# A change to a kernel

A Trainium2 kernel in Tile. Each change is traced through the code before it is run; then its result is given, and at the end why.

## The inputs

From the reference program:

~~~python
D_MODEL = 1024
BATCH = 1
SEQ = 2048
DEPTH = 1
DEC_BATCH = 8
DEC_SEQ = 16
PAST_LEN = 2048
CHUNK = 64
HEAD_DIM = 64
ATTN_WIDTH = D_MODEL // 2
N_Q_HEADS = ATTN_WIDTH // HEAD_DIM
N_KV_HEADS = 2
GROUP = N_Q_HEADS // N_KV_HEADS
KV_WIDTH = N_KV_HEADS * HEAD_DIM
WINDOW = 128
WINDOW_CHUNKS = WINDOW // CHUNK
CONV_CH = D_MODEL - ATTN_WIDTH
CONV_KERNEL = 31
D_FF = 4 * D_MODEL
PLE_DIM = 256
EPS = 1e-6
SPLITS = [ATTN_WIDTH, ATTN_WIDTH + KV_WIDTH, ATTN_WIDTH + 2 * KV_WIDTH, ATTN_WIDTH + 2 * KV_WIDTH + CONV_CH]
IN_WIDTH = ATTN_WIDTH + 2 * KV_WIDTH + 2 * CONV_CH
kernel_name = "hymba_swa_sink_conformer_stream_step"
_drawn_inputs = setup_inputs
def setup_inputs(seed: int = 0) -> dict:
    key = jax.random.key(seed)
    ks = jax.random.split(key, 32)
    f32 = jnp.float32
    def nrm(k, shape, scale):
        return jax.random.normal(k, shape, f32) * scale
    def gain(k, shape):
        return 1.0 + 0.05 * jax.random.normal(k, shape, f32)
    cache_rows = min(WINDOW, PAST_LEN)
    return {
        'x_prompt': nrm(ks[0], (BATCH, SEQ, D_MODEL), 1.0),
        'x_sample': nrm(ks[1], (DEC_BATCH, DEC_SEQ, D_MODEL), 1.0),
        'p_prompt': nrm(ks[2], (DEPTH, BATCH, SEQ, PLE_DIM), 1.0),
        'p_sample': nrm(ks[3], (DEPTH, DEC_BATCH, DEC_SEQ, PLE_DIM), 1.0),
        'cache_k': nrm(ks[4], (DEPTH, DEC_BATCH, cache_rows, N_KV_HEADS, HEAD_DIM), 1.0),
        'cache_v': nrm(ks[5], (DEPTH, DEC_BATCH, cache_rows, N_KV_HEADS, HEAD_DIM), 1.0),
        'state_conv': nrm(ks[6], (DEPTH, DEC_BATCH, CONV_KERNEL - 1, CONV_CH), 0.5),
        'norm_mix': gain(ks[7], (DEPTH, D_MODEL)),
        'w_in': nrm(ks[8], (DEPTH, D_MODEL, IN_WIDTH), D_MODEL ** -0.5),
        'sinks': nrm(ks[9], (DEPTH, N_Q_HEADS), 0.5),
        'conv_w': nrm(ks[10], (DEPTH, CONV_KERNEL, CONV_CH), CONV_KERNEL ** -0.5),
        'conv_b': nrm(ks[11], (DEPTH, CONV_CH), 0.02),
        'ln_g': gain(ks[12], (DEPTH, CONV_CH)),
        'ln_b': nrm(ks[13], (DEPTH, CONV_CH), 0.02),
        'attn_out_g': gain(ks[14], (DEPTH, ATTN_WIDTH)),
        'conv_out_g': gain(ks[15], (DEPTH, CONV_CH)),
        'w_out': nrm(ks[16], (DEPTH, D_MODEL, D_MODEL), D_MODEL ** -0.5),
        'norm_ffn': gain(ks[17], (DEPTH, D_MODEL)),
        'w_up': nrm(ks[18], (DEPTH, D_MODEL, D_FF), D_MODEL ** -0.5),
        'w_down': nrm(ks[19], (DEPTH, D_FF, D_MODEL), D_FF ** -0.5),
        'norm_ple': gain(ks[20], (DEPTH, D_MODEL)),
        'w_ple_gate': nrm(ks[21], (DEPTH, D_MODEL, D_MODEL), D_MODEL ** -0.5),
        'w_ple': nrm(ks[22], (DEPTH, PLE_DIM, D_MODEL), PLE_DIM ** -0.5),
        'final_norm': gain(ks[23], (D_MODEL,)),
    }
def setup_inputs(seed=0):
    import zlib
    import numpy as np
    out = dict(_drawn_inputs(seed))
    spreads = {}
    factors = {'sinks': 8.0, 'ln_b': 5.602, 'norm_ple': 26.329}
    for name, (base, spread) in spreads.items():
        noise = np.random.default_rng([zlib.crc32(name.encode()), seed]).standard_normal(out[name].shape)
        drawn = base * np.exp(spread * noise) if base else spread * noise
        out[name] = __import__('jax').numpy.asarray(drawn.astype(out[name].dtype))
    for name, factor in factors.items():
        out[name] = (out[name] * factor).astype(out[name].dtype)
    return out
~~~

## The kernel

This version passes the check below.

~~~python
from contextlib import ExitStack, contextmanager
import concourse.bass as bass
import concourse.tile as tile
from concourse import mybir
from concourse.bass_utils import run_bass_kernel_spmd
from concourse.masks import make_identity
F32 = mybir.dt.float32
F32R = mybir.dt.float32r
AF = mybir.ActivationFunctionType
ALU = mybir.AluOpType
AX = mybir.AxisListType
PSUM = bass.MemoryType.PSUM
DRAM = bass.MemoryType.DRAM
P = 128
D = 1024
KD = D // P
SEQ = 2048
NPT = SEQ // P
NT = NPT + 1
DB = 8
DS = 16
CC = 512
KC = 31
HALO = KC - 1
DFF = 4096
NFF = DFF // P
PLE = 256
EPS = 1e-6
ALN = 512
CH = 64
NCHUNK = SEQ // CH
CACHE = 128
SCALE = 0.125
A_BLOCKS = [[0, 1, 2], [3, 4, 5], [6, 7, 8], [9, 10, 11], [12, 13, 14], [15, 16]]
CONV_A = [([0], (3,)), ([1, 2, 3, 4], (2, 3)), ([5, 6, 7, 8], (3,))]
CONV_LATE = [([9, 10, 11, 12], (3,)), ([13, 14, 15, 16], (3,))]
A_STEPS = {1: 4, 2: 4, 3: 3, 4: 3}
B_STEPS = (2, 1)
LATE_C = 1
BEHIND = 300
B_BLOCKS = [[0, 1, 2]] + [[1 + 2 * i, 2 + 2 * i] for i in range(1, NPT // 2)]
F_BLOCKS = [[1, 2, 3, 4], [5, 6, 7, 8], [9, 10, 11, 12], [13, 14, 15], [16, 0]]
FB = 4
GRP = 4
NW, RAW, XNB = 8, 3, 4
UPB = 3
EARLY = 7
PRE, PREO = 3000, 600
NRM, NRM2 = "avaa", "vavp"
TAILC, TAILP = 26, 28
@contextmanager
def later(tc, by):
    tc.cur_priority += by
    yield
    tc.cur_priority -= by
def hymba_layer(tc, a):
    nc = tc.nc
    ctx = ExitStack()
    with ctx:
        build(ctx, tc, nc, a)
def build(ctx, tc, nc, a):
    def col(t):
        return t * P
    def y_rows(t):
        if t == 0:
            return a["y_sample"]
        return a["y_prompt"][(t - 1) * P:t * P, :]
    dram = ctx.enter_context(tc.tile_pool(name="dram", bufs=1, space=DRAM))
    H = dram.tile([P, KD, 2, NT * P], F32, name="H")
    M = [dram.tile([P, 8, P], F32, name=f"M{t}") for t in range(NT)]
    X1 = [dram.tile([P, D], F32, name=f"X1_{t}") for t in range(NT)]
    X2 = [dram.tile([P, D], F32, name=f"X2_{t}") for t in range(NT)]
    const = ctx.enter_context(tc.tile_pool(name="const", bufs=1))
    ident = const.tile([P, P], F32, name="ident")
    make_identity(nc, ident)
    mhalf = const.tile([P, 2], F32, name="mhalf")
    nc.vector.memset(mhalf, -0.5)
    ones = const.tile([P, 2], F32, name="ones")
    nc.vector.memset(ones, 1.0)
    def rstd(out, ss, inv, w=1):
        e = nc.gpsimd
        e.tensor_scalar(out, ss, inv, EPS, ALU.mult, ALU.add)
        e.tensor_tensor(out, out, mhalf[:, 0:w], ALU.pow)
    rs1 = const.tile([P, NT], F32, name="rs1")
    vec = const.tile([P, 173], F32, name="vec")
    g_mix, g_b = vec[:, 0:8], vec[:, 8:12]
    g_attn, g_conv, g_ffn, g_ple = vec[:, 20:24], vec[:, 24:28], vec[:, 28:36], vec[:, 36:44]
    sinkp, sinks = vec[:, 44:48], vec[:, 48:49]
    cw = vec[:, 49:173].rearrange("p (j c) -> p j c", c=4)
    lnr = const.tile([P, 2, CC], F32, name="lnr")
    ors = const.tile([P, NT, 2], F32, name="ors")
    nsink = const.tile([P, 5], F32, name="nsink")
    nsinkp, nsinks = nsink[:, 0:4], nsink[:, 4:5]
    def pool(stack, name, bufs=2, side="left", space=None):
        kw = dict(space=space) if space is not None else dict(side=side)
        return stack.enter_context(tc.tile_pool(name=name, bufs=bufs, reuse_waits="tile", **kw))
    def split(hi, lo, src, eng=None):
        nc.scalar.copy(hi, src)
        (eng or nc.gpsimd).tensor_tensor(lo, src, hi.bitcast(F32), ALU.subtract)
    wpool = pool(ctx, "wpool", NW)
    def weight(src, scale=None, lo_eng=None):
        raw = wpool.tile([P, D], F32, name="raw", bufs=RAW, align_bytes=ALN)
        nc.sync.dma_start(raw, src)
        w = wpool.tile([P, 2, D], F32R, name="w", align_bytes=ALN)
        if scale is None:
            split(w[:, 0], w[:, 1], raw, lo_eng)
        else:
            nc.scalar.activation(w[:, 0], raw, AF.Copy, scale=scale)
            nc.vector.scalar_tensor_tensor(w[:, 1], raw, scale, w[:, 0].bitcast(F32), ALU.mult, ALU.subtract)
        return w
    cpool = pool(ctx, "cpool")
    psc = pool(ctx, "psc", 1, space=PSUM)
    mix = ExitStack()
    upool = pool(mix, "upool", 1)
    U = [(upool if i < 2 else cpool).tile([P, 4, HALO + 512], F32, name=f"U{i}", bufs=1) for i in range(4)]
    US = upool.tile([P, 4, DB, HALO + DS], F32, name="US", bufs=1)
    nc.gpsimd.memset(U[0][:, :, 0:HALO], 0.0)
    def conv_post(accs, off, t):
        tp = psc.tile([P, CC], F32, name="c")
        for cb in range(4):
            nc.tensor.transpose(tp[:, cb * P:(cb + 1) * P], accs[cb][:, off:off + P], ident)
        st = cpool.tile([P, 6], F32, name="st")
        mv = cpool.tile([P, 2], F32, name="mv")
        nc.vector.bn_stats(st, tp)
        nc.vector.bn_aggr(mv, st)
        rs = cpool.tile([P, 1], F32, name="lrs")
        rstd(rs, mv[:, 1:2], 1.0)
        nc.vector.scalar_tensor_tensor(tp, tp, mv[:, 0:1], lnr[:, 0], ALU.subtract, ALU.mult)
        z = cpool.tile([P, CC], F32, name="z", bufs=1)
        nc.vector.scalar_tensor_tensor(z, tp, rs, lnr[:, 1], ALU.mult, ALU.add)
        nc.scalar.activation(tp, z, AF.Tanh)
        nc.vector.scalar_tensor_tensor(z, tp, 1.0, z, ALU.add, ALU.mult)
        ss = cpool.tile([P, 1], F32, name="lss")
        nc.scalar.activation(tp, z, AF.Square, accum_out=ss)
        rstd(ors[:, t, 1:2], ss, 1.0 / CC)
        zt = psc.tile([P, CC], F32, name="c")
        for cb in range(4):
            nc.tensor.transpose(zt[:, cb * P:(cb + 1) * P], z[:, cb * P:(cb + 1) * P], ident)
        zc = cpool.tile([P, 4, P], F32, name="zc", tag="z", bufs=1)
        nc.scalar.copy(zc.rearrange("p k n -> p (k n)"), zt)
        nc.sync.dma_start(M[t][:, 4:8, :], zc)
    def conv_steps(tiles, pcb):
        n = len(tiles) * P
        c0 = (tiles[0] - 1) * P
        def shape(x):
            return x[:, 0:n].rearrange("p (b s) -> p b s", b=DB) if tiles[0] == 0 else x[:, 0:n]
        tall = [cpool.tile([P, 512], F32, name="acc", bufs=4) for _ in range(4)]
        accs = [shape(x) for x in tall]
        def view(cb, j):
            if tiles[0] == 0:
                return US[:, cb, :, j:j + DS]
            return U[c0 // 512][:, cb, c0 % 512 + j:c0 % 512 + j + n]
        own = [(cb, j) for cb in range(4) if cb not in pcb for j in range(KC)]
        per = len(own) // KC
        for j in range(KC):
            for cb in pcb:
                w_, acc = cw[:, j, cb:cb + 1], accs[cb]
                if j == 0:
                    nc.gpsimd.tensor_scalar(acc, view(cb, j), w_, g_b[:, cb:cb + 1], ALU.mult, ALU.add)
                else:
                    t = shape(cpool.tile([P, 512], F32, name="tap", align_bytes=ALN))
                    nc.scalar.activation(t, view(cb, j), AF.Copy, scale=w_)
                    nc.gpsimd.tensor_tensor(acc, acc, t, ALU.add)
            for cb, i in own[j * per:(j + 1) * per]:
                w_ = cw[:, i, cb:cb + 1]
                if i == 0:
                    pacc = shape(psc.tile([P, CC], F32, name="c"))
                    nc.vector.tensor_scalar(pacc, view(cb, i), w_, g_b[:, cb:cb + 1], ALU.mult, ALU.add)
                else:
                    nc.vector.scalar_tensor_tensor(accs[cb] if i == KC - 1 else pacc, view(cb, i), w_, pacc,
                                                   ALU.mult, ALU.add)
            yield
        for i, t in enumerate(tiles):
            conv_post(tall, i * P, t)
            yield
    def steps(gen, k, *after):
        with ExitStack() as st:
            st.enter_context(later(tc, BEHIND))
            for i in after:
                st.enter_context(tc.issue_after(i.ins))
            for _ in range(k):
                next(gen, None)
    conv_a = (x for block in CONV_A for x in conv_steps(*block))
    conv_l = (x for block in CONV_LATE for x in conv_steps(*block))
    pa = ExitStack()
    apool = pool(pa, "apool", side="right")
    psa = pool(pa, "psa", space=PSUM)
    xt_q = {}
    def load_x(t):
        xt = apool.tile([P, D], F32, name="xt", bufs=3)
        nc.sync.dma_start(xt, a["x"][t])
        xt_q[t] = xt
    w_ag = [None] * 8
    def load_w_in(i, lo_eng=None):
        return weight(a["w_in"][i].rearrange("p k n -> p (k n)"), 0.5 if 6 <= i < 10 else None, lo_eng)
    def norm_tile(t, first):
        xt = xt_q.pop(t)
        xn = apool.tile([P, D], F32, name="xn", bufs=3)
        ss = apool.tile([P, 1], F32, name="ss", bufs=4)
        nc.scalar.activation(xn, xt, AF.Square, accum_out=ss)
        rs = apool.tile([P, 1], F32, name="rs", bufs=4)
        rstd(rs, ss, 1.0 / D)
        if first:
            nc.vector.tensor_scalar(xn, xt, rs, None, ALU.mult)
        else:
            nc.scalar.activation(xn, xt, AF.Copy, scale=rs)
        return xn
    def transpose_split(dst, xns, gain, ps, tag, bufs):
        n = len(xns) * P
        for k in range(KD):
            tp = ps.tile([P, 512], F32, name=tag, bufs=bufs)
            for i, xn in enumerate(xns):
                nc.tensor.transpose(tp[:, i * P:(i + 1) * P], xn[:, k * P:(k + 1) * P], ident)
            d = dst(k)
            nc.scalar.activation(d[:, 0, 0:n], tp[:, 0:n], AF.Copy, scale=gain[:, k:k + 1])
            nc.vector.scalar_tensor_tensor(d[:, 1, 0:n], tp[:, 0:n], gain[:, k:k + 1],
                                           d[:, 0, 0:n].bitcast(F32), ALU.mult, ALU.subtract)
    def proj(ps, w, act, n):
        i = 0
        for k in range(KD):
            m = act(k)
            for wp, ap_ in ((0, 0), (0, 1), (1, 0)):
                nc.tensor.matmul(ps, w(wp, k), m[:, ap_, 0:n], start=(i == 0), stop=(i == 3 * KD - 1))
                i += 1
    for t in A_BLOCKS[0]:
        load_x(t)
    nc.sync.dma_start(vec, a["vec"])
    xns0 = [norm_tile(t, True) for t in A_BLOCKS[0]]
    w_ag[0] = load_w_in(6)
    w_ag[4] = load_w_in(10, nc.vector)
    nc.sync.dma_start(lnr, a["lnr"].partition_broadcast(P))
    nc.gpsimd.tensor_scalar(lnr, lnr, 0.5, None, ALU.mult)
    nc.vector.tensor_scalar(nsink, vec[:, 44:49], -1.0, None, ALU.mult)
    for bi, tiles in enumerate(A_BLOCKS):
        n = len(tiles) * P
        for t in tiles if bi else ():
            load_x(t)
        xns = [norm_tile(t, False) for t in tiles] if bi else xns0
        hns = [apool.tile([P, 2, 2, 384], F32R, name="hn", bufs=7, align_bytes=ALN) for _ in range(KD // 2)]
        transpose_split(lambda k: hns[k // 2][:, k % 2], xns, g_mix, psa, "tr", 3)
        for k in range(0, KD, 2):
            nc.sync.dma_start(H[:, k:k + 2, :, col(tiles[0]):col(tiles[0]) + n],
                              hns[k // 2][:, :, :, 0:n].bitcast(F32))
        if bi == 0:
            for i in (1, 5, 2, 6, 3, 7):
                w_ag[i] = load_w_in(6 + i)
            usr = apool.tile([P, D], F32, name="xt", bufs=3)[:, 0:960].rearrange("p (c b r) -> p c b r", c=4, b=DB)
            nc.sync.dma_start(usr, a["state_t"])
            for cb in range(4):
                nc.scalar.copy(US[:, cb, :, 0:HALO], usr[:, cb])
        for cb in range(4):
            pa_ = psa.tile([P, 512], F32, name="mm", bufs=4)
            proj(pa_[:, 0:n], lambda wp, k: w_ag[cb][:, wp, k * P:(k + 1) * P], lambda k: hns[k // 2][:, k % 2], n)
            pg_ = psa.tile([P, 512], F32, name="mm", bufs=4)
            proj(pg_[:, 0:n], lambda wp, k: w_ag[4 + cb][:, wp, k * P:(k + 1) * P], lambda k: hns[k // 2][:, k % 2], n)
            th = apool.tile([P, 384], F32, name="tg", bufs=2)
            ta = nc.scalar.activation(th[:, 0:n], pg_[:, 0:n], AF.Tanh, scale=0.5)
            o = 0
            if tiles[0] == 0:
                glu = nc.vector.scalar_tensor_tensor(
                    US[:, cb, :, HALO:HALO + DS], th[:, 0:P].rearrange("p (b s) -> p b s", b=DB), 1.0,
                    pa_[:, 0:P].rearrange("p (b s) -> p b s", b=DB), ALU.add, ALU.mult)
                o = P
            while o < n:
                c0 = col(tiles[0]) + o - P
                w = min(n - o, 512 - c0 % 512)
                ub, c0 = U[c0 // 512], HALO + c0 % 512
                glu = nc.vector.scalar_tensor_tensor(ub[:, cb, c0:c0 + w], th[:, o:o + w], 1.0, pa_[:, o:o + w],
                                               ALU.add, ALU.mult)
                o += w
            steps(conv_a, A_STEPS.get(bi, 0), glu, ta)
        for t in tiles:
            if t in (4, 8, 12):
                nc.gpsimd.tensor_copy(U[t // 4][:, :, 0:HALO], U[t // 4 - 1][:, :, 512:512 + HALO])
    pa.close()
    pb = ExitStack()
    psmp = ExitStack()
    spool = pool(psmp, "spool", 1, side="right")
    kn = spool.tile([P, DB, DS], F32, name="kn")
    qb = spool.tile([P, DB, 2, 4, DS], F32, name="qb")
    vtn = spool.tile([P, P], F32, name="vtn")
    bpool = pool(pb, "bpool", side="right")
    psb = pool(pb, "psb", space=PSUM)
    def load_h(tiles):
        hns = []
        for k in range(KD):
            h = bpool.tile([P, 2, 384], F32R, name="hnb", bufs=8, align_bytes=ALN)
            n = len(tiles) * P
            ld = nc.sync.dma_start(h[:, :, 0:n].bitcast(F32), H[:, k, :, col(tiles[0]):col(tiles[0]) + n])
            hns.append(h)
        return hns, ld
    wq = {}
    with later(tc, -PRE):
        hns0 = load_h(B_BLOCKS[0])
        for i in (4, 5, 0, 1, 2, 3):
            wq[i] = load_w_in(i, nc.vector if i in (4, 0, 2) else None)
    VA = {}
    def softmax(pl, sps, nk, npair, negs, sk):
        mx = pl.tile([P, 4], F32, name="mx")
        g = npair // len(sps)
        for i, s in enumerate(sps):
            nc.vector.tensor_reduce(mx[:, i * g:(i + 1) * g], s, AX.X, ALU.max)
        nm = pl.tile([P, 4], F32, name="nm")
        nc.vector.scalar_tensor_tensor(nm[:, 0:npair], mx[:, 0:npair], -SCALE, negs, ALU.mult, ALU.min)
        pr_ = pl.tile([P, 4, 192], F32, name="pr")
        den = pl.tile([P, 4], F32, name="den")
        for i in range(npair):
            nc.scalar.activation(pr_[:, i, 0:nk], sps[i // g][:, i % g, :], AF.Exp,
                                 bias=nm[:, i:i + 1], scale=SCALE, accum_out=den[:, i:i + 1])
        es = pl.tile([P, 4], F32, name="es")
        nc.vector.tensor_tensor(es[:, 0:npair], nm[:, 0:npair], sk, ALU.add)
        ex = nc.scalar.activation(es[:, 0:npair], es[:, 0:npair], AF.Exp)
        nc.vector.tensor_tensor(den[:, 0:npair], den[:, 0:npair], es[:, 0:npair], ALU.add)
        rc = pl.tile([P, 4], F32, name="rc")
        return pr_, rc, (nc.vector.reciprocal(rc[:, 0:npair], den[:, 0:npair]), ex)
    def chunk_attention(c, qt, qi, kt, mta, moff):
        npv = min(c, 2) * CH
        nk = npv + CH
        k0 = P + qi * CH - npv
        sps = []
        for kv in range(2):
            s = psb.tile([P, 512], F32, name="s")
            sv = s[:, 0:384].rearrange("p (g n) -> p g n", g=2)
            for p in range(2):
                nc.tensor.matmul(sv[:, p, 0:nk],
                                 qt[kv * 64:(kv + 1) * 64, qi, 2 * p:2 * p + 2].rearrange("p j q -> p (j q)"),
                                 kt[kv * 64:(kv + 1) * 64, k0:k0 + nk], start=True, stop=True)
            sps.append(sv[:, :, 0:nk])
        pr_, rc, last = softmax(bpool, sps, nk, 4, nsinkp, sinkp)
        for i in range(4):
            pv, ri = pr_[:, i, 0:nk], rc[:, i:i + 1]
            e_ = (NRM2 if c >= TAILC else NRM)[i]
            if e_ == 'a':
                nc.scalar.activation(pv, pv, AF.Copy, scale=ri)
            else:
                (nc.gpsimd if e_ == 'p' else nc.vector).tensor_scalar(pv, pv, ri, None, ALU.mult)
        pts = []
        if npv:
            t1 = psb.tile([P, 512], F32, name="pt")
            for i in range(4):
                nc.tensor.transpose(t1[0:npv, i * P:(i + 1) * P], pr_[:, i, 0:npv], ident)
            p1 = bpool.tile([P, 4, P], F32, name="p1")
            nc.scalar.copy(p1[0:npv], t1[0:npv, :].rearrange("p (i r) -> p i r", i=4))
            pts.append((p1, VA[c - npv // CH], npv))
        t2 = psb.tile([P, 512], F32, name="pt")
        for i in range(4):
            nc.tensor.transpose(t2[0:CH, i * P:(i + 1) * P], pr_[:, i, npv:nk], ident)
        p2 = bpool.tile([P, 4, P], F32, name="p2")
        (nc.vector.tensor_copy if c >= TAILP else nc.scalar.copy)(p2[0:CH], t2[0:CH, :].rearrange("p (i r) -> p i r", i=4))
        pts.append((p2, VA[c], CH))
        o = psb.tile([P, 512], F32, name="o", bufs=1)
        for j, (pp, va, n) in enumerate(pts):
            for kv in range(2):
                nc.tensor.matmul(o[kv * 64:(kv + 1) * 64, kv * 256:(kv + 1) * 256], va[0:n, kv * 64:(kv + 1) * 64],
                                 pp[0:n, 2 * kv:2 * kv + 2].rearrange("k i r -> k (i r)"),
                                 start=(j == 0), stop=(j == len(pts) - 1))
        for kv in range(2):
            hv = slice(kv * 64, (kv + 1) * 64)
            nc.scalar.copy(mta[hv, :, moff:moff + CH],
                           o[hv, kv * 256:(kv + 1) * 256].rearrange("p (j q) -> p j q", j=4))
        return last
    mts = spool.tile([P, 4, P], F32, name="mts")
    def sample_batch(b):
        vc = bpool.tile([P, P], F32, name="vc")
        nc.sync.dma_start(vc, a["cache_vt"][:, b])
        ks = bpool.tile([P, CACHE + DS], F32, name="ks")
        nc.sync.dma_start(ks[:, 0:CACHE], a["cache_kt"][:, b])
        nc.scalar.copy(ks[:, CACHE:CACHE + DS], kn[:, b])
        tp = psb.tile([P, 512], F32, name="pt")
        nc.tensor.transpose(tp[0:DS, 0:P], vtn[:, b * DS:(b + 1) * DS], ident)
        vn = bpool.tile([P, P], F32, name="vn")
        nc.scalar.copy(vn[0:DS], tp[0:DS, 0:P])
        s = psb.tile([P, 512], F32, name="s")
        nc.tensor.matmul(s[:, 0:CACHE + DS], qb[:, b].rearrange("p v j s -> p (v j s)"), ks, start=True, stop=True)
        pr_, rc, _ = softmax(bpool, [s[:, 0:CACHE + DS].rearrange("p (g n) -> p g n", g=1)], CACHE + DS, 1,
                          nsinks, sinks)
        tp = psb.tile([P, 512], F32, name="pt")
        nc.tensor.transpose(tp[:, 0:P], pr_[:, 0, 0:CACHE], ident)
        nc.tensor.transpose(tp[0:DS, P:2 * P], pr_[:, 0, CACHE:CACHE + DS], ident)
        p1 = bpool.tile([P, 4, P], F32, name="p1")
        nc.scalar.copy(p1[:, 0, :], tp[:, 0:P])
        nc.scalar.copy(p1[0:DS, 1, :], tp[0:DS, P:2 * P])
        o = psb.tile([P, 512], F32, name="o", bufs=1)
        nc.tensor.matmul(o[:, 0:P], p1[:, 0, :], vc, start=True, stop=False)
        nc.tensor.matmul(o[:, 0:P], p1[0:DS, 1, :], vn[0:DS], start=False, stop=True)
        on = bpool.tile([P, P], F32, name="on")
        nc.vector.tensor_scalar(on, o[:, 0:P], rc[:, 0:1], None, ALU.mult)
        ot = psb.tile([P, 512], F32, name="pt")
        nc.tensor.transpose(ot[:, 0:P], on, ident)
        for kv in range(2):
            nc.scalar.copy(
                mts[kv * 64:(kv + 1) * 64, :, b * DS:(b + 1) * DS],
                ot[kv * 64:(kv + 1) * 64, kv * 64:(kv + 1) * 64].rearrange("p (j s) -> p j s", j=4))
    def attn_stat(t, mta):
        sq = psb.tile([P, 512], F32, name="pt").rearrange("p (j n) -> p j n", j=4)
        nc.scalar.activation(sq, mta, AF.Square)
        sr = bpool.tile([P, P], F32, name="sra", bufs=1)
        nc.vector.tensor_reduce(sr, sq.rearrange("p j n -> p n j"), AX.X, ALU.add)
        st = psb.tile([P, 512], F32, name="pt")
        nc.tensor.matmul(st[:, 0:1], sr, ones[:, 0:1], start=True, stop=True)
        nc.vector.tensor_scalar(ors[:, t, 0:1], st[:, 0:1], 1.0 / CC, EPS, ALU.mult, ALU.add)
        nc.gpsimd.tensor_tensor(ors[:, t, 0:1], ors[:, t, 0:1], mhalf[:, 0:1], ALU.pow)
    nc.gpsimd.memset(qb, 0.0)
    for bi, tiles in enumerate(B_BLOCKS):
        n = len(tiles) * P
        hns, ld = load_h(tiles) if bi else hns0
        o = P if tiles[0] == 0 else 0
        pos = col(tiles[0]) + o - P
        qt = bpool.tile([P, 4, 4, CH], F32, name="qt")
        kt_n = bpool.tile([P, P + 256], F32, name="kt")
        vt_n = bpool.tile([P, CH + 256], F32, name="vt")
        if pos:
            nc.scalar.copy(kt_n[:, 0:P], kt[:, 256:256 + P])
            nc.scalar.copy(vt_n[:, 0:CH], vt[:, 256:256 + CH])
        kt, vt = kt_n, vt_n
        for i in (4, 5, 0, 1, 2, 3):
            ps = psb.tile([P, 512], F32, name="mm")
            proj(ps[:, 0:n], lambda wp, k: wq[i][:, wp, k * P:(k + 1) * P], lambda k: hns[k], n)
            src = ps[:, o:n]
            if i < 4:
                dst = qt[:, :, i, :]
                src = src.rearrange("p (c q) -> p c q", q=CH)
            elif i == 4:
                dst = kt[:, P:P + 256]
            else:
                dst = vt[:, CH:CH + 256]
            nc.scalar.copy(dst, src)
            if o:
                src = ps[:, 0:P].rearrange("p (b s) -> p b s", b=DB)
                if i == 4:
                    nc.vector.tensor_copy(kn, src)
                elif i == 5:
                    nc.vector.tensor_copy(vtn, ps[:, 0:P])
                else:
                    for kv in range(2):
                        hf_ = slice(kv * 64, (kv + 1) * 64)
                        nc.vector.tensor_copy(qb[hf_, :, kv, i, :], src[hf_])
        if o:
            nc.sync.dma_start(a["new_k_sample"].rearrange("p (b s) -> p b s", b=DB), kn)
            nc.sync.dma_start(a["new_v_sample"], vtn)
        n -= o
        c0 = pos // CH
        nch = n // CH
        for c in range(max(c0 - 1, 0), c0 + nch):
            w = P if c < c0 + nch - 1 else CH
            tp = psb.tile([P, 512], F32, name="pt")
            nc.tensor.transpose(tp[0:w, 0:P], vt[:, CH + (c - c0) * CH:CH + (c - c0) * CH + w], ident)
            va = bpool.tile([P, P], F32, name="va", bufs=5)
            nc.scalar.copy(va[0:w, :], tp[0:w, 0:P])
            VA[c] = va
        if bi == len(B_BLOCKS) - 1:
            nc.sync.dma_start(a["new_v_prompt"], vt[:, CH + P:CH + 256])
            nc.sync.dma_start(a["new_k_prompt"], kt[:, 256:256 + P])
        if bi == 3:
            nc.sync.dma_start(a["new_conv_sample"], US[:, :, :, DS:DS + HALO])
            nc.sync.dma_start(a["new_conv_prompt"], U[3][:, :, 512:512 + HALO])
        for i in range(nch):
            if i % 2 == 0:
                mta = bpool.tile([P, 4, P], F32, name="mta")
            late = chunk_attention(c0 + i, qt, i, kt, mta, i % 2 * CH)
            steps(conv_a, B_STEPS[i % 2], *late)
            if i == 1:
                sample_batch(bi)
            if i % 2:
                nc.sync.dma_start(M[1 + (c0 + i) // 2][:, 0:4, :], mta)
                attn_stat(1 + (c0 + i) // 2, mta)
    nc.sync.dma_start(M[0][:, 0:4, :], mts)
    attn_stat(0, mts)
    wo = [None] * KD
    def load_wo():
        for k in range(KD):
            g = g_attn[:, k:k + 1] if k < 4 else g_conv[:, k - 4:k - 3]
            wo[k] = weight(a["w_out"][k * P:(k + 1) * P, :], g)
    with later(tc, -PREO), tc.issue_after(ld.ins):
        load_wo()
    def residual(t, nh, xt, acc, h, ss):
        xs = xt[:, nh * 512:(nh + 1) * 512]
        nc.vector.scalar_tensor_tensor(xs, acc, ors[:, t, h:h + 1], xs, ALU.mult, ALU.add)
        if h:
            nc.scalar.activation(acc, xs, AF.Square, accum_out=ss[:, nh:nh + 1])
    def c_end(t, xt, ss):
        nc.sync.dma_start(X1[t], xt)
        nc.gpsimd.tensor_tensor(ss[:, 0:1], ss[:, 0:1], ss[:, 1:2], ALU.add)
        rstd(rs1[:, t:t + 1], ss[:, 0:1], 1.0 / D)
    def c_tile(t, ps_, mt, xt, ms, acct):
        nc.sync.dma_start(mt, M[t])
        nc.sync.dma_start(xt, a["x"][t])
        for i, m in enumerate(ms):
            split(m[:, 0], m[:, 1], mt[:, 2 * i:2 * i + 2])
        ss = cpool.tile([P, 2], F32, name="oss")
        for nh in range(2):
            for h in range(2):
                ps = ps_.tile([P, 512], F32, name="acc", **acct)
                i = 0
                for k in range(4 * h, 4 * h + 4):
                    for ap_, wp in ((0, 0), (0, 1), (1, 0)):
                        nc.tensor.matmul(ps, ms[k // 2][:, ap_, k % 2, :], wo[k][:, wp, nh * 512:(nh + 1) * 512],
                                         start=(i == 0), stop=(i == 11))
                        i += 1
                residual(t, nh, xt, ps, h, ss)
        c_end(t, xt, ss)
    C_EARLY = F_BLOCKS[0] + F_BLOCKS[1] + [0]
    for i, t in enumerate(C_EARLY[:EARLY]):
        if i % 2 == 0:
            xe = upool.tile([P, 2, D], F32, name="xe", tag=f"U{i // 2 % 2}", bufs=1)
        c_tile(t, psb, upool.tile([P, 8, P], F32, name="mte", tag="US", bufs=1), xe[:, i % 2],
               [bpool.tile([P, 2, 2, P], F32R, name="mse", tag="hnb", bufs=8, align_bytes=ALN) for _ in range(4)],
               dict(tag="mm"))
    pb.close()
    mix.close()
    pfl = ExitStack()
    hpool = pool(pfl, "hpool", 1)
    pc = ExitStack()
    opool = pool(pc, "opool", side="right")
    ps2 = pool(pc, "ps2", space=PSUM)
    hfs = {}
    def mlp_front(bi, ps, tag, bufs):
        tiles = F_BLOCKS[bi]
        hf = hpool.tile([P, KD, 2, FB * P], F32R, name="hf", align_bytes=ALN)
        hfs[bi] = hf
        xns = []
        for t in tiles:
            xn = hpool.tile([P, D], F32, name="xnf", bufs=XNB)
            nc.sync.dma_start(xn, X1[t])
            nc.vector.tensor_scalar(xn, xn, rs1[:, t:t + 1], None, ALU.mult)
            xns.append(xn)
        transpose_split(lambda k: hf[:, k, :, 0:len(tiles) * P], xns, g_ffn, ps, tag, bufs)
    for t in C_EARLY[EARLY:]:
        c_tile(t, ps2, opool.tile([P, 8, P], F32, name="mt"), opool.tile([P, D], F32, name="xc"),
               [opool.tile([P, 2, 2, P], F32R, name="ms", bufs=8, align_bytes=ALN) for _ in range(4)], dict(bufs=4))
        if t == F_BLOCKS[1][-1]:
            mlp_front(0, ps2, "sp", 2)
    pc.close()
    psmp.close()
    pf = ExitStack()
    fpool = pool(pf, "fpool", side="right")
    psf = pool(pf, "psf", 4, space=PSUM)
    def up_ps(name):
        return psf.tile([P, 512], F32, name=name, tag="up", bufs=UPB)
    def c_late_front(t):
        mt = hpool.tile([P, 8, P], F32, name="mtl", tag="xnf", bufs=XNB)
        xt = hpool.tile([P, D], F32, name="xcl", tag="xnf", bufs=XNB)
        nc.sync.dma_start(mt, M[t])
        nc.sync.dma_start(xt, a["x"][t])
        ms = []
        for h in range(2):
            m = fpool.tile([P, 2, 4, P], F32R, name="msl", tag="ht", bufs=GRP + 2, align_bytes=ALN)
            split(m[:, 0], m[:, 1], mt[:, 4 * h:4 * h + 4])
            ms.append(m)
        return xt, ms
    def c_late_half(t, h, xt, ms, ss):
        pd = [psf.tile([P, 512], F32, name="accl", tag="d") for _ in range(2)]
        i = 0
        for k in range(4):
            for ap_, wp in ((0, 0), (0, 1), (1, 0)):
                for nh in range(2):
                    nc.tensor.matmul(pd[nh], ms[h][:, ap_, k, :], wo[4 * h + k][:, wp, nh * 512:(nh + 1) * 512],
                                     start=(i == 0), stop=(i == 11))
                i += 1
        for nh in range(2):
            residual(t, nh, xt, pd[nh], h, ss)
    def c_late(tiles):
        load_wo()
        for i in range(0, len(tiles), 2):
            pair = [(t, *c_late_front(t), fpool.tile([P, 2], F32, name="osl", bufs=3)) for t in tiles[i:i + 2]]
            for h in range(2):
                for t, xt, ms, ss in pair:
                    c_late_half(t, h, xt, ms, ss)
            for t, xt, ms, ss in pair:
                c_end(t, xt, ss)
    def ple_front(t):
        x2 = fpool.tile([P, D], F32, name="x2", tag="accf", bufs=FB)
        nc.sync.dma_start(x2, X2[t])
        pe = cpool.tile([P, PLE], F32, name="pe", tag="acc", bufs=4)
        nc.sync.dma_start(pe, a["pt"][t])
        xn = hpool.tile([P, D], F32, name="xng", tag="xnf", bufs=XNB)
        ss = fpool.tile([P, 1], F32, name="fss", bufs=3)
        nc.scalar.activation(xn, x2, AF.Square, accum_out=ss)
        rs = fpool.tile([P, 1], F32, name="frs", bufs=3)
        rstd(rs, ss, 1.0 / D)
        nc.vector.tensor_scalar(xn, x2, rs, None, ALU.mult)
        xg = [fpool.tile([P, D], F32R, name="xg", tag="ht", bufs=GRP + 2, align_bytes=ALN) for _ in range(2)]
        xp = cpool.tile([P, 2, PLE], F32R, name="xp", tag="tap", align_bytes=ALN)
        split(xp[:, 0], xp[:, 1], pe)
        for q, nk in ((0, 4), (4, 4)):
            tp = up_ps("tr")
            for i in range(nk):
                nc.tensor.transpose(tp[:, i * P:(i + 1) * P], xn[:, (q + i) * P:(q + i + 1) * P], ident)
            sl = slice(q * P, (q + nk) * P)
            nc.scalar.copy(xg[0][:, sl], tp[:, 0:nk * P])
            nc.vector.tensor_tensor(xg[1][:, sl], tp[:, 0:nk * P], xg[0][:, sl].bitcast(F32), ALU.subtract)
        return x2, xg, xp
    order = [t for b in F_BLOCKS for t in b]
    wg, fr = [], {}
    fn = cpool.tile([P, D], F32, name="fn", tag="U2", bufs=1)
    nc.sync.dma_start(fn, a["final_norm"].partition_broadcast(P))
    def ple_start():
        wgh = hpool.tile([P, FB, 2, D], F32R, name="wgh", tag="hf", align_bytes=ALN)
        with later(tc, -PRE):
            for k in range(KD + 2):
                src = a["w_ple_gate"][k * P:(k + 1) * P, :] if k < KD else a["w_ple"][(k - KD) * P:(k - KD + 1) * P, :]
                g = g_ple[:, k:k + 1] if k < KD else 0.5
                if k < 5 or k == KD + 1:
                    w = weight(src, g)
                else:
                    w = wgh[:, k - 5]
                    raw = wpool.tile([P, D], F32, name="raw", bufs=RAW, align_bytes=ALN)
                    nc.sync.dma_start(raw, src)
                    nc.scalar.activation(w[:, 0], raw, AF.Copy, scale=g)
                    nc.vector.scalar_tensor_tensor(w[:, 1], raw, g, w[:, 0].bitcast(F32), ALU.mult, ALU.subtract)
                wg.append(w)
        fr[0] = ple_front(order[0])
    for bi, tiles in enumerate(F_BLOCKS):
        n = len(tiles) * P
        hf = hfs.pop(bi)
        accs = []
        for t in tiles:
            acc = fpool.tile([P, D], F32, name="accf", bufs=FB)
            nc.sync.dma_start(acc, X1[t])
            accs.append(acc)
        for g in range(NFF // GRP):
            last = g == NFF // GRP - 1
            if last and bi == LATE_C:
                c_late([t for b in F_BLOCKS[bi + 1:] for t in b if t])
            hts, wds = [], []
            for f in range(g * GRP, (g + 1) * GRP):
                wu = weight(a["w_up"][f].rearrange("p k n -> p (k n)"))
                wd = weight(a["w_down"][f * P:(f + 1) * P, :], None, nc.vector if f % 4 >= len(tiles) else None)
                wds.append(wd)
                ht = fpool.tile([P, 2, FB * P], F32R, name="ht", bufs=GRP + 2, align_bytes=ALN)
                hts.append(ht)
                ps = up_ps("up")
                proj(ps[:, 0:n], lambda wp, k: wu[:, wp, k * P:(k + 1) * P], lambda k: hf[:, k], n)
                r = fpool.tile([P, 512], F32, name="relu", bufs=2)
                nc.scalar.activation(r[:, 0:n], ps[:, 0:n], AF.Relu)
                sq = nc.scalar.activation(ht[:, 0, 0:n], r[:, 0:n], AF.Square)
                nc.vector.scalar_tensor_tensor(ps[:, 0:n], ps[:, 0:n], 0.0, r[:, 0:n], ALU.max, ALU.mult)
                hs = nc.vector.tensor_tensor(ht[:, 1, 0:n], ps[:, 0:n], ht[:, 0, 0:n].bitcast(F32), ALU.subtract)
                if f % 2:
                    steps(conv_l, 1, hs, sq)
            if last:
                if bi + 1 < len(F_BLOCKS):
                    mlp_front(bi + 1, psf, "up", UPB)
                else:
                    ple_start()
            for i, t in enumerate(tiles):
                pd = [psf.tile([P, 512], F32, name="d") for _ in range(2)]
                j = 0
                for f in range(GRP):
                    for hp, wp in ((0, 0), (0, 1), (1, 0)):
                        for nh in range(2):
                            nc.tensor.matmul(pd[nh], hts[f][:, hp, i * P:(i + 1) * P],
                                             wds[f][:, wp, nh * 512:(nh + 1) * 512],
                                             start=(j == 0), stop=(j == 3 * GRP - 1))
                        j += 1
                for nh in range(2):
                    xs = accs[i][:, nh * 512:(nh + 1) * 512]
                    ad = nc.vector.tensor_tensor(xs, pd[nh], xs, ALU.add)
                steps(conv_l, 1, ad, sq)
        for i, t in enumerate(tiles):
            nc.sync.dma_start(X2[t], accs[i])
    def ple_back(t, x2, xg, xp):
        ss = fpool.tile([P, 2], F32, name="gss", bufs=2)
        rs = fpool.tile([P, 2], F32, name="grs", bufs=2)
        yt = hpool.tile([P, D], F32, name="yt", tag="xnf", bufs=XNB)
        h0, h1 = slice(0, 512), slice(512, 1024)
        for nh, ns in enumerate((h0, h1)):
            pg = psf.tile([P, 512], F32, name="pg", tag="d")
            i = 0
            for k in range(KD):
                for ap_, wp in ((0, 0), (0, 1), (1, 0)):
                    nc.tensor.matmul(pg, xg[ap_][:, k * P:(k + 1) * P], wg[k][:, wp, ns],
                                     start=(i == 0), stop=(i == 3 * KD - 1))
                    i += 1
            pq = psf.tile([P, 512], F32, name="pq", tag="d")
            i = 0
            for k in range(2):
                for ap_, wp in ((0, 0), (0, 1), (1, 0)):
                    nc.tensor.matmul(pq, xp[:, ap_, k * P:(k + 1) * P], wg[KD + k][:, wp, ns],
                                     start=(i == 0), stop=(i == 5))
                    i += 1
            th = fpool.tile([P, 512], F32, name="thg", tag="relu", bufs=2)
            nc.scalar.activation(th, pg, AF.Tanh, scale=0.5)
            nc.vector.scalar_tensor_tensor(th, th, 1.0, pq, ALU.add, ALU.mult)
            nc.vector.tensor_tensor(x2[:, ns], x2[:, ns], th, ALU.add)
            nc.scalar.activation(th, x2[:, ns], AF.Square, accum_out=ss[:, nh:nh + 1])
            if nh == 0:
                nc.gpsimd.tensor_scalar(rs[:, 0:1], ss[:, 0:1], 1.0 / D, EPS, ALU.mult, ALU.add)
                nc.gpsimd.tensor_tensor(yt[:, h0], x2[:, h0], fn[:, h0], ALU.mult)
        nc.gpsimd.tensor_scalar(rs[:, 1:2], ss[:, 1:2], 1.0 / D, rs[:, 0:1], ALU.mult, ALU.add)
        nc.gpsimd.tensor_tensor(rs[:, 1:2], rs[:, 1:2], mhalf[:, 0:1], ALU.pow)
        nc.vector.scalar_tensor_tensor(yt[:, h1], x2[:, h1], rs[:, 1:2], fn[:, h1], ALU.mult, ALU.mult)
        nc.scalar.activation(yt[:, h0], yt[:, h0], AF.Copy, scale=rs[:, 1:2])
        for ns in (h0, h1):
            nc.sync.dma_start(y_rows(t)[:, ns], yt[:, ns])
    for i, t in enumerate(order):
        if i + 1 < NT:
            fr[i + 1] = ple_front(order[i + 1])
        ple_back(t, *fr.pop(i))
    pf.close()
    pfl.close()
_OUTS = [
    ("y_prompt", (SEQ, D)),
    ("y_sample", (DB * DS, D)),
    ("new_k_prompt", (P, CACHE)),
    ("new_v_prompt", (P, CACHE)),
    ("new_conv_prompt", (P, 4, HALO)),
    ("new_k_sample", (P, DB * DS)),
    ("new_v_sample", (P, DB * DS)),
    ("new_conv_sample", (P, 4, DB, HALO)),
]
def layout_in(inputs):
    import numpy as np
    g = {k: np.asarray(v) for k, v in inputs.items()}
    c = np.ascontiguousarray
    def cols(v):
        return v.reshape(-1, P).T
    def heads(v):
        return v.reshape(2, 4, 64, -1).transpose(1, 0, 2, 3).reshape(512, -1)
    w_in, w_out, sinks = g["w_in"][0], g["w_out"][0], g["sinks"][0]
    vec = np.concatenate([
        cols(g["norm_mix"][0]), cols(g["conv_b"][0]), cols(g["ln_g"][0]), cols(g["ln_b"][0]),
        heads(g["attn_out_g"][0]).reshape(4, P).T, cols(g["conv_out_g"][0]),
        cols(g["norm_ffn"][0]), cols(g["norm_ple"][0]),
        np.repeat(sinks.reshape(4, 2).T, 64, axis=0), np.repeat(sinks, 16)[:, None],
        g["conv_w"][0].reshape(KC * 4, P).T,
    ], axis=1)
    return {
        "x": c(np.concatenate([g["x_sample"].reshape(1, P, D), g["x_prompt"].reshape(NPT, P, D)])),
        "pt": c(np.concatenate([g["p_sample"].reshape(1, P, 2, P), g["p_prompt"].reshape(NPT, P, 2, P)])
                .transpose(0, 3, 2, 1)).reshape(NT, P, PLE),
        "vec": c(vec),
        "w_in": c(np.concatenate([heads(w_in[:, 0:512].T).T, w_in[:, 512:]], axis=1)
                  .reshape(KD, P, 14, P).transpose(2, 1, 0, 3)),
        "state_t": c(g["state_conv"][0].reshape(DB, HALO, 4, P).transpose(3, 2, 0, 1)),
        "cache_kt": c(g["cache_k"][0].reshape(DB, CACHE, P).transpose(2, 0, 1)),
        "cache_vt": c(g["cache_v"][0].reshape(DB, CACHE, P).transpose(1, 0, 2)),
        "w_out": c(np.concatenate([heads(w_out[0:512]), w_out[512:]])),
        "w_up": c(g["w_up"][0].reshape(KD, P, NFF, P).transpose(2, 1, 0, 3)),
        "w_down": c(g["w_down"][0]),
        "lnr": c(np.stack([g["ln_g"][0].reshape(-1), g["ln_b"][0].reshape(-1)])),
        "w_ple_gate": c(g["w_ple_gate"][0]),
        "w_ple": c(g["w_ple"][0]),
        "final_norm": c(g["final_norm"]),
    }
def layout_out(o):
    return (
        o["y_prompt"].reshape(1, SEQ, D),
        o["y_sample"].reshape(DB, DS, D),
        o["new_k_prompt"].T.reshape(1, 1, CACHE, 2, 64),
        o["new_v_prompt"].T.reshape(1, 1, CACHE, 2, 64),
        o["new_conv_prompt"].transpose(2, 1, 0).reshape(1, 1, HALO, CC),
        o["new_k_sample"].T.reshape(1, DB, DS, 2, 64),
        o["new_v_sample"].T.reshape(1, DB, DS, 2, 64),
        o["new_conv_sample"].transpose(2, 3, 1, 0).reshape(1, DB, HALO, CC),
    )
def kernel(**inputs):
    import numpy as np
    import concourse.bacc as bacc
    nc = bacc.Bacc("TRN2", target_bir_lowering=False, num_devices=1)
    arrays, aps = {}, {}
    for name, arr in layout_in(inputs).items():
        arrays["in_" + name] = arr
        aps[name] = nc.dram_tensor("in_" + name, arr.shape, mybir.dt.from_np(arr.dtype), kind="ExternalInput").ap()
    for name, shape in _OUTS:
        aps[name] = nc.dram_tensor("out_" + name, shape, F32, kind="ExternalOutput").ap()
    with tile.TileContext(nc, schedule_with_timeline_sim=True) as tc:
        hymba_layer(tc, aps)
    r = run_bass_kernel_spmd(nc, [arrays], core_ids=[0])
    got = layout_out({name: np.asarray(r.results[0]["out_" + name]) for name, _ in _OUTS})
    return tuple(np.ascontiguousarray(v) for v in got)
~~~

## The check

Each version is built for the chip and then run in the instruction-level simulator with its race detector on. The run must end, and the outputs must be finite and agree with the reference within bounds. A version can fail by a data race, a semaphore race, a deadlock, NaN or inf, wrong values, a read of memory that it has not written, or a refusal by the build. The simulator fills memory that was never written with NaN and refuses most reads of bytes that still belong to an earlier tile. Tile gives a tile its slot at its first write; tiles of one tag take their slots in the order in which the code first writes them, while other ready work may be reordered; a deadlock over slots is found when the kernel is built.

## Change 1, to the kernel above

~~~diff
--- before.py
+++ after.py
@@ -327,33 +327,39 @@
                                  kt[kv * 64:(kv + 1) * 64, k0:k0 + nk], start=True, stop=True)
             sps.append(sv[:, :, 0:nk])
         pr_, rc, last = softmax(bpool, sps, nk, 4, nsinkp, sinkp)
+        own = bpool.tile([P, 4, CH], F32, name="own")
         for i in range(4):
-            pv, ri = pr_[:, i, 0:nk], rc[:, i:i + 1]
-            e_ = (NRM2 if c >= TAILC else NRM)[i]
-            if e_ == 'a':
-                nc.scalar.activation(pv, pv, AF.Copy, scale=ri)
-            else:
-                (nc.gpsimd if e_ == 'p' else nc.vector).tensor_scalar(pv, pv, ri, None, ALU.mult)
-        pts = []
+            ri = rc[:, i:i + 1]
+            nc.vector.tensor_scalar(own[:, i], pr_[:, i, npv:nk], ri, None, ALU.mult)
+            if npv:
+                pv = pr_[:, i, 0:npv]
+                e_ = (NRM2 if c >= TAILC else NRM)[i]
+                if e_ == 'a':
+                    nc.scalar.activation(pv, pv, AF.Copy, scale=ri)
+                else:
+                    (nc.gpsimd if e_ == 'p' else nc.vector).tensor_scalar(pv, pv, ri, None, ALU.mult)
         if npv:
             t1 = psb.tile([P, 512], F32, name="pt")
             for i in range(4):
                 nc.tensor.transpose(t1[0:npv, i * P:(i + 1) * P], pr_[:, i, 0:npv], ident)
             p1 = bpool.tile([P, 4, P], F32, name="p1")
             nc.scalar.copy(p1[0:npv], t1[0:npv, :].rearrange("p (i r) -> p i r", i=4))
-            pts.append((p1, VA[c - npv // CH], npv))
         t2 = psb.tile([P, 512], F32, name="pt")
-        for i in range(4):
-            nc.tensor.transpose(t2[0:CH, i * P:(i + 1) * P], pr_[:, i, npv:nk], ident)
-        p2 = bpool.tile([P, 4, P], F32, name="p2")
-        (nc.vector.tensor_copy if c >= TAILP else nc.scalar.copy)(p2[0:CH], t2[0:CH, :].rearrange("p (i r) -> p i r", i=4))
-        pts.append((p2, VA[c], CH))
+        for kv in range(2):
+            nc.tensor.transpose(t2[:, kv * P:(kv + 1) * P], own[:, 2 * kv:2 * kv + 2].rearrange("p i n -> p (i n)"), ident)
+        p2 = bpool.tile([P, 2, P], F32, name="p2")
+        (nc.vector.tensor_copy if c >= TAILP else nc.scalar.copy)(p2, t2[:, 0:2 * P].rearrange("p (i r) -> p i r", i=2))
         o = psb.tile([P, 512], F32, name="o", bufs=1)
-        for j, (pp, va, n) in enumerate(pts):
+        for kv in range(2) if npv else ():
+            nc.tensor.matmul(o[kv * 64:(kv + 1) * 64, kv * 256:(kv + 1) * 256],
+                             VA[c - npv // CH][0:npv, kv * 64:(kv + 1) * 64],
+                             p1[0:npv, 2 * kv:2 * kv + 2].rearrange("k i r -> k (i r)"), start=True, stop=False)
+        for i in range(2):
+            rows = slice(i * CH, (i + 1) * CH)
             for kv in range(2):
-                nc.tensor.matmul(o[kv * 64:(kv + 1) * 64, kv * 256:(kv + 1) * 256], va[0:n, kv * 64:(kv + 1) * 64],
-                                 pp[0:n, 2 * kv:2 * kv + 2].rearrange("k i r -> k (i r)"),
-                                 start=(j == 0), stop=(j == len(pts) - 1))
+                nc.tensor.matmul(o[kv * 64:(kv + 1) * 64, (2 * kv + i) * P:(2 * kv + i + 1) * P],
+                                 VA[c - i][rows, kv * 64:(kv + 1) * 64], p2[rows, kv],
+                                 start=(npv == 0), stop=True)
         for kv in range(2):
             hv = slice(kv * 64, (kv + 1) * 64)
             nc.scalar.copy(mta[hv, :, moff:moff + CH],
@@ -412,6 +418,8 @@
         if pos:
             nc.scalar.copy(kt_n[:, 0:P], kt[:, 256:256 + P])
             nc.scalar.copy(vt_n[:, 0:CH], vt[:, 256:256 + CH])
+        else:
+            nc.gpsimd.memset(vt_n[:, 0:CH], 0.0)
         kt, vt = kt_n, vt_n
         for i in (4, 5, 0, 1, 2, 3):
             ps = psb.tile([P, 512], F32, name="mm")
@@ -441,7 +449,7 @@
         n -= o
         c0 = pos // CH
         nch = n // CH
-        for c in range(max(c0 - 1, 0), c0 + nch):
+        for c in range(c0 - 1, c0 + nch):
             w = P if c < c0 + nch - 1 else CH
             tp = psb.tile([P, 512], F32, name="pt")
             nc.tensor.transpose(tp[0:w, 0:P], vt[:, CH + (c - c0) * CH:CH + (c - c0) * CH + w], ident)
~~~

### Trace

1. Hunks in order.
- Hunk 1a: new SBUF tile `own` [128,4,64] fp32 in `bpool` (2 slots, 1 KiB each). VectorE writes the normalised own-chunk probabilities there; `pr_` is scaled in place only on `0:npv`.
- Hunk 1b: `t2` (PSUM tag `pt`) takes two 128x128 transposes instead of four; `p2` shrinks to [128,2,128].
- Hunk 1c: PV matmuls into `o` (PSUM tag `o`, one bank): previous-chunk matmuls first, then four own-chunk matmuls with `rows` 0:64 (i=0) and 64:128 (i=1), reading `VA[c - i]`.
- Hunk 2: GpSimd memset of `vt_n[:, 0:CH]` when `pos` is 0.
- Hunk 3: the `VA` loop starts at `c0 - 1` also for block 0, creating `VA[-1]` (tag `va`, bufs=5).

2. `own`. Softmax writes `pr_[:, i, 0:nk]` for i=0..3. The read `pr_[:, i, npv:nk]` is 0:64 for c=0, 64:128 for c=1, 128:192 from c=2 on. All written. `rc[:, 0:4]` is written by the reciprocal just before, on VectorE; Tile places the semaphore for that same-engine read. Inputs all start at partition 0 in SBUF, so the operands are legal. All four `own[:, i]` are written before the transposes read them.

3. Transpose layout. `own[:, 2kv:2kv+2]` is 128 contiguous columns, index i·64+n. After the transpose, `t2[i*64+n, kv*128+r]` holds pair 2kv+i, key n, row r. The copy reads `t2[:, 0:256]`, both halves written on all 128 partitions. So `p2[rows_i, kv]` is [64 keys,128 rows] of pair 2kv+i, at partitions i·64. The output columns `(2*kv+i)*P` equal kv·256+i·128, the place pair 2kv+i had in the old `"k i r -> k (i r)"` layout. The indices agree.

4. Does `VA[c - i][rows]` hold chunk c's values? `VA[c]` is the transpose of `vt[:, CH+(c-c0)*CH : +w]`: rows 0:64 are chunk c, rows 64:128 chunk c+1 when w=128. For i=0, `VA[c][0:64]` is chunk c. For i=1, `VA[c-1][64:128]` is chunk c, needing w=128 for c-1. Block 0: pos=0, c0=0, nch=4, VA[-1..3]; w=64 only for c=3. Chunks 0..3 read VA[-1..2] rows 64:128, all w=128. Block 1: pos=256, c0=4, VA[3] is rebuilt with w=128 from `vt[:, 0:128]`, whose columns 64:128 are chunk 4. Last block: c0=28, chunk 31 reads VA[30], w=128. Both operands start at partition 64 for i=1, matching each other. Values are right.

5. `VA[-1]`. It transposes `vt[:, 0:128]`: columns 0:64 from the new memset, 64:128 from `dst = vt[:, CH:CH + 256]`. The memset targets SBUF, legal for GpSimd, and covers what was unwritten. Slots: block 0 now holds five `va` tiles against bufs=5. Block 1's first write of VA[3] waits for VA[-1], released after chunk 0. Old readers reached back to `VA[c - 2]`; chunk 4 reads VA[2], while block 1 writes five new tiles before chunk 4 in program order. Is that a sixth live tile? Block 1 writes VA[3..7]; block 0's VA[2] is read by chunk 4, whose softmax does not depend on VA[7]. Block 0's VA[3] is replaced in the dict and dies after chunk 3. In the passing code block 2 meets the same count: VA[6] live plus VA[7..11], with the last write able to wait until chunk 8's matmuls release VA[6]. Live need at chunk 4 is VA[2], VA[3], VA[4], three slots; freed slots are those of VA[-1], 0, 1, 3. The write of VA[7] holds a `pt` bank while waiting, leaving one `pt` slot for `t1` then `t2` in turn. Tag order matters: VA[6] takes the fourth freed slot, VA[7] waits on VA[2], and chunk 4 proceeds with the other `pt` slot. Block 1 now has the pattern of every later block, and chunk 4 can finish and release.

6. Written-bits, npv>0 (c=1, c=16, c=31). kv=0: `start=True` writes partitions 0:64, columns 0:256, clearing the bank's bits on quadrants 0-1. kv=1: partitions 64:128, columns 256:512, quadrants 2-3, independent of the first. Then own matmuls have `start=False`: i=0 adds to columns 0:128 (kv0) and 256:384 (kv1); i=1 adds to 128:256 and 384:512. Every target has its bit set. Sums are correct. `stop=True` on i=0 before i=1 accumulates: the Trainium skill, page "PSUM — Partial Sum Buffer", states the last flag has no effect on the bits. Whether the simulator checks more is not printed.

7. Written-bits, c=0. All four have `start=True`. i=1, kv=0 clears bits on quadrants 0-1 but not data; columns 0:128 keep their result, and nothing accumulates on them later. The final copies read columns kv·256:(kv+1)·256, all written. Finite and right.

8. Row tiles in one bank. In the old code every matmul into `o` had operands starting at partition 0 (`va[0:n]`, `pp[0:n]`). Now i=0 uses K=64 at partitions 0:64 and i=1 uses K=64 at partitions 64:128: two row tiles of the 64-row tiling. Sequence on TensorE for c=0:
- M1: rows 0:64, out partitions 0:64, cols 0:128
- M2: rows 0:64, out 64:128, cols 256:384
- M3: rows 64:128, out 0:64, cols 128:256
- M4: rows 64:128, out 64:128, cols 384:512

M1 and M3 write the same bank and quadrants 0-1; M2 and M4 the same bank and quadrants 2-3. Can they overlap? The Trainium skill, page "TensorE: Matmul & The Clock Gate", says matmuls on different row groups start in order a few ns apart and run concurrently. The PSUM page says two TensorE writes from different row tiles into one bank and quadrant collide, even at disjoint columns, and that software must synchronise them. What separates M1 from M3? No data dependence: the columns are disjoint. Tile gives two TensorE instructions queue order only. M3's operand `p2` comes from the same copy M1 waited on, and VA[-1] was written earlier, so M3 has no wait that implies M1 completed. M2 sits between them but occupies rows 0:64 and does not hold rows 64:128; M4 against M2 has only M3 between. The score matmuls also use rows 0:64 and 64:128, but each kv takes its own `s` tile and hence its own bank; `o` is a single tile with `bufs=1`. Nothing closes this: it is a PSUM bank conflict at chunk 0 and in every chunk after.

9. Remaining places. For c=1 the previous-chunk matmuls have K=64 on rows 0:64, joining the same conflict with M3 and M4. PSUM use: tags unchanged, `psb` still mm 2, pt 2, s 2, o 1 plus `psc` 1, eight banks. SBUF: `own` adds 2 KiB; `p2` drops from 2×2 KiB to 2×1 KiB; net zero. `pts` is removed and no longer used.

10. Weighing. Values, slots, space and written-bits close. The unsynchronised row tiles writing the one `o` bank do not, and occur on every schedule from chunk 0. The uncertainty is whether the detector models row tiles, whether the build refuses it first, or whether Tile orders the pair. The forecast is a data race as a PSUM bank conflict.

Verdict before the run: it fails with a data race (chance of passing: 22 in 100).

### Result

The version failed with a data race.

~~~text
PsumBankConflict: PSUM bank conflict (core 0): PE WRITE(o_2670) and the earlier PE WRITE(o_2670) both use PSUM bank 7, partitions 0-31, and nothing orders them: the earlier instruction is PE instruction #1493 and engine PE is only synchronized with PE instructions through #1482. PSUM collision: two Tensor Engine matmuls from different row tiles (stationary operands at SBUF partitions 0 and 64, tiling mode 64x64) write the same PSUM bank quadrant (partitions 0-63 and 0-63) without ordering. The PE array runs different row tiles of one tiling mode concurrently; on trn2 this is NRT error 1004 (PSUM_COLLISION) at 4 or more fp32 columns per matmul and silently wrong sums at 1-2 columns.
Prior Instruction I-2671 :  PE Matmult wait:S[Activation_49]>=225 out=[dt.float32@o_2670_set:[[512, 64], [1, 128]]] in=[dt.float32@p2_2668_set:[[256, 64], [1, 128]], dt.float32@va_2622_set:[[128, 64], [1, 64]]] start_tensor_calc=True stop_tensor_calc=True tile_size=(64, 64) tile_position=(0, 0) 
Current Instruction I-2673 :  PE Matmult out=[dt.float32@o_2670_set+128:[[512, 64], [1, 128]]] in=[dt.float32@p2_2668_set+16384:[[256, 64], [1, 128]], dt.float32@va_2618_set+8192:[[128, 64], [1, 64]]] start_tensor_calc=True stop_tensor_calc=True tile_size=(64, 64) tile_position=(64, 0) 
~~~

## Why change 1 failed

Another version passed the same check. Against the failing version (the hunks that bear on the fault; 2 others are left out):

~~~diff
--- before.py
+++ after.py
@@ -326,7 +326,11 @@
                                  qt[kv * 64:(kv + 1) * 64, qi, 2 * p:2 * p + 2].rearrange("p j q -> p (j q)"),
                                  kt[kv * 64:(kv + 1) * 64, k0:k0 + nk], start=True, stop=True)
             sps.append(sv[:, :, 0:nk])
-        pr_, rc, last = softmax(bpool, sps, nk, 4, nsinkp, sinkp)
+        pr_, rc, last = softmax(bpool, sps, nk, 4, nsinkp, sinkp, P - npv if npv else 0)
+        if 0 < npv < P:
+            nc.gpsimd.memset(pr_[:, :, 0:P - npv], 0.0)
+        npv = P if npv else 0
+        nk = npv + CH
         own = bpool.tile([P, 4, CH], F32, name="own")
         for i in range(4):
             ri = rc[:, i:i + 1]
@@ -349,21 +353,18 @@
             nc.tensor.transpose(t2[:, kv * P:(kv + 1) * P], own[:, 2 * kv:2 * kv + 2].rearrange("p i n -> p (i n)"), ident)
         p2 = bpool.tile([P, 2, P], F32, name="p2")
         (nc.vector.tensor_copy if c >= TAILP else nc.scalar.copy)(p2, t2[:, 0:2 * P].rearrange("p (i r) -> p i r", i=2))
-        o = psb.tile([P, 512], F32, name="o", bufs=1)
-        for kv in range(2) if npv else ():
-            nc.tensor.matmul(o[kv * 64:(kv + 1) * 64, kv * 256:(kv + 1) * 256],
-                             VA[c - npv // CH][0:npv, kv * 64:(kv + 1) * 64],
-                             p1[0:npv, 2 * kv:2 * kv + 2].rearrange("k i r -> k (i r)"), start=True, stop=False)
-        for i in range(2):
+        os_ = [psb.tile([P, 512], F32, name="o", bufs=1), psb.tile([P, 512], F32, name="o2", tag="pt")]
+        for i, o in enumerate(os_):
+            for kv in range(2) if npv else ():
+                nc.tensor.matmul(o[kv * 64:(kv + 1) * 64, 0:P], VA[c - 2][0:npv, kv * 64:(kv + 1) * 64],
+                                 p1[0:npv, 2 * kv + i], start=True, stop=False)
+        for i, o in enumerate(os_):
             rows = slice(i * CH, (i + 1) * CH)
             for kv in range(2):
-                nc.tensor.matmul(o[kv * 64:(kv + 1) * 64, (2 * kv + i) * P:(2 * kv + i + 1) * P],
-                                 VA[c - i][rows, kv * 64:(kv + 1) * 64], p2[rows, kv],
+                nc.tensor.matmul(o[kv * 64:(kv + 1) * 64, 0:P], VA[c - i][rows, kv * 64:(kv + 1) * 64], p2[rows, kv],
                                  start=(npv == 0), stop=True)
-        for kv in range(2):
-            hv = slice(kv * 64, (kv + 1) * 64)
-            nc.scalar.copy(mta[hv, :, moff:moff + CH],
-                           o[hv, kv * 256:(kv + 1) * 256].rearrange("p (j q) -> p j q", j=4))
+        for i, o in enumerate(os_):
+            nc.scalar.copy(mta[:, 2 * i:2 * i + 2, moff:moff + CH], o[:, 0:P].rearrange("p (j q) -> p j q", j=2))
         return last
     mts = spool.tile([P, 4, P], F32, name="mts")
     def sample_batch(b):
~~~

The four own-chunk matmuls all write the one tile `o`. `rows = slice(i * CH, (i + 1) * CH)` puts both operands at partition 0 for i=0 and at partition 64 for i=1: two row tiles of the 64x64 tiling. The message names chunk 0 (both with `start_tensor_calc=True`). I-2671 at `tile_position=(0, 0)` writes partitions 0-63, columns 0:128; I-2673 at `tile_position=(64, 0)` writes the same partitions at `o_2670_set+128`, in bank 7, and carries no wait.

The rule stands in the message and in the Trainium skill, page "PSUM — Partial Sum Buffer": different row tiles may not write one bank and quadrant at once, even at disjoint columns. The two agree. At 128 columns a chip would be exposed to error 1004 as well (not run).

In the original `chunk_attention` every matmul into `o` read `va[0:n]` and `pp[0:n]`, starting at partition 0, so only one row position wrote the bank.

The passing version cures it. `os_` gives i=0 the tile `o` and i=1 the tile `o2` (tag `pt`), two live tiles in different banks. It also zero-pads `pr_` and sets `npv = P if npv else 0`, so chunk 1's previous-chunk matmuls, which write both banks, are 128 rows deep rather than a 64-row tile at partition 0 that would meet the partition-64 tile in `o2`. `VA[c - 2]` is then `VA[-1]`, whose first 64 rows are zeros.

The trace in hindsight. The forecast was right. Step 8 decided it: its M1 and M3 are I-2671 and I-2673, with the same partitions, columns and missing wait. Step 5 holds: "Block 0's VA[3] is replaced in the dict and dies after chunk 3" is true, and so is its five-slot count; the result confirms that the build found no slot deadlock. Step 8's statement that Tile gives queue order only rested on no printed kernel line; the message confirms it. The result settles step 10's doubts: the detector models row tiles, the build did not refuse, and Tile did not order the pair. Step 6's doubt about `stop=True` was not reached.

To carry over. When a change moves matmul operands to start at partition 64 (or another row tile) beside matmuls at partition 0 of the same tiling, check which PSUM tile each writes: different row tiles must not write the same bank and quadrant without a wait or an explicit drain between them, even at disjoint columns.
